# A change to a kernel

A Trainium2 kernel in raw Bass. Each change is traced through the code before it is run; then its result is given, and at the end why.

## The inputs

From the reference program:

~~~python
D_MODEL = 1024
BATCH = 1
SEQ = 512
DEPTH = 2
CHUNK = 64
Q_BLOCK = 128
D_MIX = D_MODEL
N_GROUPS = 4
GROUP_WIDTH = D_MIX // N_GROUPS
HEAD_DIM = 64
GROUP_HEADS = GROUP_WIDTH // HEAD_DIM
MLA_Q_LORA = D_MODEL // 4
MLA_KV_LORA = D_MODEL // 8
MLA_NOPE = HEAD_DIM
MLA_ROPE = HEAD_DIM // 2
MLA_V = HEAD_DIM
ROPE_BASE = 10000.0
DIFF_QK = HEAD_DIM // 2
IDX_HEADS = 8
IDX_DIM = 32
TOPK_MAX = 256
CONV_WIDTH = 3
NUM_BUCKETS = 32
MAX_DISTANCE = 128
N_BIAS_HEADS = 2 * GROUP_HEADS + GROUP_HEADS
NORM_EPS = 1e-6
NEG = -1e30
IN_COLS = sum(w for _, w in IN_SPLITS)
DEPTH_2 = 1
MIX_WIDTH = D_MODEL
N_HEADS = MIX_WIDTH // HEAD_DIM
N_HEADS_B = N_HEADS // 4
N_HEADS_A = N_HEADS - N_HEADS_B
WIDTH_A = N_HEADS_A * HEAD_DIM
WIDTH_B = N_HEADS_B * HEAD_DIM
DILATED_PATTERNS = ((128, 1), (512, 4), (2048, 16))
DIL_BLOCK = 128
MOBA_BLOCK = 256
MOBA_TOPK = 3
MOBA_QCHUNK = 64
N_MEM = 256
CROSS_HEADS = 4
CROSS_HEAD_DIM = D_MODEL // CROSS_HEADS
REL_BUCKETS = 32
def setup_inputs(seed=0):
    out = dict(first_inputs(seed))
    for name, value in second_inputs(seed + 1).items():
        if name != "x":
            out[name + "_2"] = value
    return out
def setup_inputs(seed=0):
    import zlib
    import numpy as np
    out = dict(_drawn_inputs(seed))
    spreads = {}
    factors = {'mla_qa_g': 8.0,
     'mla_kva_g': 7.48,
     'g_out_b_2': 3.321,
     'g_cross_2': 8.0,
     'g_mem_2': 8.0,
     'g_ffn2_2': 3.751}
    for name, (base, spread) in spreads.items():
        noise = np.random.default_rng([zlib.crc32(name.encode()), seed]).standard_normal(out[name].shape)
        drawn = base * np.exp(spread * noise) if base else spread * noise
        out[name] = __import__('jax').numpy.asarray(drawn.astype(out[name].dtype))
    for name, factor in factors.items():
        out[name] = (out[name] * factor).astype(out[name].dtype)
    return out
~~~

## The kernel

This version passes the check below. Parts that the changes do not touch are left out, as marked.

~~~python
from contextlib import ExitStack
import numpy as np
import concourse.bass as bass
from concourse import mybir
P = 128
S = 512
D = 1024
KC = D // P
NT = S // P
NQB = S // P
DEPTH = 2
CHUNK = 64
# ... lines 13 to 16 left out
HD = 64
EPS = 1e-6
NEG = 1e30
TAKEN = -3e38
RING = 4
SLOT = 8 * P
LAYER_SLOTS = 44
# ... lines 24 to 26 left out
P_NORM, P_QA, P_KVA, P_SUBLN, P_CONV, P_LINIT, P_LCOMP, P_LAM = 0, 8, 10, 11, 12, 18, 19, 20
N_PAR = P_LAM + 4 * 32
G_FFN1, G_MIX, G_OUT, G_CROSS, G_MEM, G_FFN2, G_FINAL, G_FIRST = range(0, 64, 8)
N_GAIN = 64
ARENA = 27304
FW = 640
N_B1, N_B2 = 12, 16
B2_EARLY = 9
F32 = mybir.dt.float32
F32R = mybir.dt.float32r
# ... lines 37 to 43 stand in the diff
TAKE = ("QI0", "QI1", "KI", "KR", "CQ0", "CQ1", "CKV", "BQ0", "BK0", "VT0", "BQ1", "BK1", "VT1", "UK", "UV", "UQ",
        "GT0", "GT1", "GT2", "GT3", "DB0", "VT2", "DB1", "VT3", "SQ0", "SK0", "SQ1", "SK1", "DC0", "DC1",
# ... lines 46 to 49 left out
JOBS = ("QI0", "QI1", "KI", "KR", "CQ0", "CQ1", "CKV", "BQ0", "BK0", "VT0") + tuple(n for n in FILLERS if n[:2] not in ("VN", "UK", "UV")) \
# ... lines 51 to 58 left out
RAW = tuple(SLOT_OF[name] for name in ("UK", "UV", "UQ"))
LAYER_SPLIT = LAYER_SLOTS - len(RAW)
# ... lines 61 to 80 left out
GROUP_B = 2
# ... lines 82 to 120 left out
def split_no(n):
    return SPLIT_NO[n]
def low_no(n):
    return sum(on_pool(m) == on_pool(n) for m in SPLITS if m < n)
def half_of(n):
    return split_no(n) % 2
# ... lines 127 to 133 left out
IDX_AT = ((0, 0), (0, 4), (1, 0), (1, 4), (2, 0), (2, 4))
LATENT_AT = ((2, 5), (2, 7), (3, 1))
# ... lines 136 to 141 stand in the diff
def step_qb(s):
    return QB_ORDER[s // 2 % 4 if s < B_STEPS else s % 4]
# ... lines 144 to 232 left out
R_NORM, R_LATENT, R_SUBLN, LAYER_ROOTS = 0, 1, 2, 3
R_FIRST, R_MIX, R_MEM, R_HEADS, R_CROSS, R_FFN2, R_FINAL = range(DEPTH * LAYER_ROOTS, DEPTH * LAYER_ROOTS + 7)
N_FIRST, N_MIX, N_CROSS, N_FFN2, N_FINAL = range(DEPTH, DEPTH + 5)
# ... lines 236 to 246 left out
def rounded(ap):
    return ap.bitcast(F32R)
def build(nc, x, wstream, params, gains, tab1, tab2, hot1, hot2, rope, ident_in, mem, lines1, lines2, out):
    ctx = ExitStack()
    with ctx:
# ... lines 252 to 259 left out
        def sem(name):
            return ctx.enter_context(nc.semaphore(name))
        def bank(name):
            return ctx.enter_context(nc.psum_tensor(name, [P, S], F32))
        proj = [bank("proj0"), bank("proj1")]
        score = [bank("score0"), bank("score1")]
        turned = [bank("turned0"), bank("turned1")]
        opsum = [bank("o0"), bank("o1")]
        ring = sb("ring", [P, RING, SLOT])
        wlo = over("wlo", "ring", [P, RING, SLOT])
        whi = sb("whi", [P, 2, SLOT])
        xT = sb("xT", [P, KC, S])
        hhi = sb("hhi", [P, KC, S])
        hlo = sb("hlo", [P, KC, S])
# ... lines 274 to 276 left out
        ident = sb("ident", [P, P])
        ones = sb("ones", [P, P])
        prob = sb("prob", [P, 4, S])
        sq = prob
        pT = sb("pT", [P, 4, S])
# ... lines 282 to 287 left out
        par = sb("par", [P, N_PAR])
        gain = sb("gain", [P, N_GAIN])
# ... lines 290 to 292 left out
        ms = sb("ms", [P, 16])
# ... lines 294 to 334 left out
        xnat = view(NT, D)
        linebuf, hotbuf, tabbuf = view(2, FW), view(2, FW), view(2, 16)
# ... lines 337 to 354 left out
        onat = view(NT, D)
# ... lines 356 to 359 left out
        wload = [sem(f"wload{s}") for s in range(RING)]
# ... lines 361 to 367 stand in the diff
        bias1_masked, zero2_set, gain2_ready = sem("bias1_masked"), sem("zero2_set"), sem("gain2_ready")
        job_done = sem("job_done")
        job_free = [sem("job_free0"), sem("job_free1")]
        sq_ready, sq_added, sum_done = sem("sq_ready"), sem("sq_added"), sem("sum_done")
        mean_ready, root_ready = sem("mean_ready"), sem("root_ready")
        spread_ready, spread_done = sem("spread_ready"), sem("spread_done")
# ... lines 374 to 376 left out
        hh_ready, h_ready = sem("hh_ready"), sem("h_ready")
# ... lines 378 to 392 left out
        wi_turned, wi_copied = sem("wi_turned"), sem("wi_copied")
# ... lines 394 to 399 stand in the diff
        rrow_step = sem("rrow_step")
# ... lines 401 to 427 left out
        spread = [tmp[:, :, :].rearrange("p a b -> p (a b)").rearrange("p (a b) -> p a b", b=P),
# ... lines 429 to 431 left out
        def bank_of(name):
            return (PRE_JOBS + JOB[name]) % 2
        def uses(L, name):
            return L * (LAYER_JOBS // 2) + (PRE_JOBS + JOB[name]) // 2
        def wait_out(eng, L, *names):
            for b in range(2):
                last = max((JOB[name] for name in names if bank_of(name) == b), default=None)
                if last is not None:
                    eng.wait_ge(job_free[b], uses(L, JOBS[last]) + 1)
        def wait_out2(eng, *jobs):
            for j in jobs:
                eng.wait_ge(job_free[j % 2], j // 2 + 1)
        def slot_used(eng, n):
            for at, j0, parts in ((FFN1_AT, FFN1_JOB, 0), (FFN2_AT, FFN2_JOB, 2 * KC)):
                if at <= n < at + 2 * FC:
                    eng.wait_ge(job_done, j0 + n - at + 1)
                    return
                m = n - at - 2 * FC
                if 0 <= m < 3 * KC:
                    if m % 3 < 2:
                        eng.wait_ge(part_done, parts + m // 3 * 2 + m % 3 + 1)
                    else:
                        eng.wait_ge(job_done, j0 + 2 * FC + m // 3 + 1)
                    return
            name = MIX_TAKE[n - PAIR_AT]
            if name in V_FIRST:
                eng.wait_ge(kv_part, V_FIRST.index(name) + 1)
            else:
# ... lines 460 to 479 stand in the diff
            def load(n, s):
                src = wstream[n] if isinstance(n, int) else wstream[bass.ds(n, 1)].rearrange("a p n -> p (a n)")
                sp.dma_start(ring[:, s, :], src).then_inc(wload[s], 16)
            with sp.Fori(0, DEPTH) as L:
                for i in range(LAYER_SLOTS):
                    sp.wait_ge(job_done, layer_job(L, JOBS[SLOT_JOB[i]]) + 1)
                    to = i + RING
                    load(L * LAYER_SLOTS + (TAKE_FROM[to] if to < LAYER_SLOTS else to), i % RING)
            def load_v(n):
# ... lines 489 to 491 left out
                sp.dma_start(ring[:, n % RING, :].rearrange("p (b n) -> p b n", b=2), src).then_inc(wload[n % RING], 16)
# ... lines 493 to 511 left out
            sp.wait_ge(job_done, FFN1_JOB + FFN_JOBS)
            load_bias2(range(B2_EARLY, N_B2))
            sp.dma_start(memnat, mem.rearrange("(t p) d -> p t d", p=P)).then_inc(mem_loaded, 16)
            load2(PAIR_AT, FFN2_AT)
            load_ffn(FFN2_AT, FFN2_JOB)
            for n in range(8):
                t, half = n // 2, n % 2
                sp.wait_ge(onat_ready[half], t + 1)
                sp.dma_start(out[t * P:(t + 1) * P, half * S:(half + 1) * S], onat[:, t, half * S:(half + 1) * S])\
                    .then_inc(out_saved, 16)
            sp.wait_ge(out_saved, 16 * 8)
        @block.gpsimd
        def _(pool):
# ... lines 525 to 529 left out
            pool.memset(halves[HD:P, 1:2], 1.0).then_inc(ones_set, 1)
            def root(n):
# ... lines 532 to 538 stand in the diff
            def add_square(ready, count, c):
                pool.wait_ge(sq_ready, ready + 1)
                if c > 1:
                    pool.wait_ge(sq_added, count - 1)
                pool.tensor_tensor(sq[:, 3, :], sq[:, 0, :] if c == 1 else sq[:, 3, :], sq_last if c == KC - 1 else sq[:, c % 3, :],
# ... lines 544 to 552 stand in the diff
            pool.wait_ge(bias1_loaded, 16 * (N_B1 + 1))
            pool.wait_ge(bias1_masked, 1)
            pool.memset(bias1[0:CHUNK, :, 0:CHUNK], NEG).then_inc(bias1_masked, 1)
            pool.wait_ge(bias1_masked, 2)
            def layer(L):
# ... lines 558 to 564 stand in the diff
                prepare_after("KI")
                prepare_after("KR")
# ... lines 567 to 574 left out
                pool.wait_ge(mean_ready, L * 2 + 2)
# ... lines 576 to 580 left out
                for h in range(4):
                    pool.tensor_tensor(kA[rows, h, :], krope[rows, 0, :], krope[rows, 1, :], ALU.add).then_inc(kA_ready, 1)
# ... lines 583 to 602 left out
                def c_bias(a):
# ... lines 604 to 610 left out
                    pool.tensor_tensor(cbias[:, n % 4, 0:width(qb)], index[:, qb - 1, 0:width(qb)],
                                       rising(bias1[:, 8 + 2 * pair + h, :], width(qb)), ALU.add).then_inc(cbias_ready, 1)
                for s in range(FILL_STEPS):
# ... lines 614 to 624 left out
                    for a in (2 * s + 4, 2 * s + 5):
                        if a in cbias_users:
# ... lines 627 to 633 stand in the diff
                    if c > 1:
                        pool.wait_ge(sqg_added, L * (KC - 2) + (c - 1))
                    pool.tensor_tensor(sqg[0], sqg[0], sqg_of(c), ALU.add).then_inc(sqg_added, 1)
            with pool.Fori(0, DEPTH - 1) as L:
# ... lines 638 to 642 left out
            pool.wait_ge(mean_ready, SPREAD_NO[R_FIRST] + 1)
            root(2 * NT)
            add_squares(N_MIX)
            norm_root(SPREAD_NO[R_MIX])
            pool.wait_ge(job_done, FFN1_JOB + FFN_JOBS)
            pool.memset(bias2[:, N_B2, :], 0.0).then_inc(zero2_set, 1)
# ... lines 649 to 655 stand in the diff
                if s - 2 in O2_STEP and O2_STEP[s - 2] == GROUP_B - 1:
                    pool.wait_ge(o2sq_ready, GROUP_B)
                    pool.tensor_tensor(o2sqB[:, 0, :], o2sqB[:, 0, :], o2sqB[:, 1, :], ALU.add).then_inc(o2B_added, 1)
                if s - 2 in O2_STEP and O2_STEP[s - 2] > GROUP_B:
# ... lines 660 to 663 left out
                    pool.tensor_tensor(o2sq[:, 0, :], o2sq[:, 0, :], o2sq[:, 1, :], ALU.add).then_inc(o2sq_added, 1)
# ... lines 665 to 669 left out
            pool.wait_ge(mean_ready, SPREAD_NO[R_HEADS] + 1)
            root(2 * NT)
            add_squares(N_CROSS)
            norm_root(SPREAD_NO[R_CROSS])
            add_squares(N_FFN2)
            norm_root(SPREAD_NO[R_FFN2])
            add_squares(N_FINAL)
            norm_root(len(SPREAD_NO) + 2 * DEPTH)
# ... lines 678 to 684 stand in the diff
                        pe.wait_ge(job_free[j % 2], j // 2)
# ... lines 686 to 699 stand in the diff
                n = w.shape[1]
                for t in range(blocks):
                    mm = pe.matmul(to[:, col + n * t:col + n * (t + 1)], chunk[:, t * P:(t + 1) * P], w,
# ... lines 703 to 709 stand in the diff
                    mm = pe.matmul(to[row0:row0 + rows, t * P:(t + 1) * P], ones[:, 0:rows], factors[:, t, :],
                                   start=True, stop=True)
                return mm
            def norm_spread(r):
                pe.wait_ge(spread_ready, r + 1)
                spread_roots(turned[1], spread[0]).then_inc(spread_done, 1)
            def products(b, s, h, blocks, hi, lo, rhs, first=True, last=True, there=None):
                for n, k in enumerate(blocks):
                    if there is not None:
                        there(k)
                    cols = slice(k % 8 * P, (k % 8 + 1) * P)
                    for p, (w, v) in enumerate(((whi[:, h, cols], hi), (whi[:, h, cols], lo), (wlo[:, s, cols], hi))):
                        mm = pe.matmul(b, rounded(w), rounded(rhs(v, k)), start=(first and n == 0 and p == 0),
                                       stop=(last and n == len(blocks) - 1 and p == 2))
# ... lines 724 to 730 stand in the diff
                    if on_pool(i):
                        pe.wait_ge(pool_lo_ready, L * POOL_LOWS + (low_no(i) + 1))
                    else:
                        pe.wait_ge(lo_ready, L * (LAYER_SPLIT - POOL_LOWS) + (low_no(i) + 1))
                def h_there(k):
                    if k == SUM_CHUNK:
                        norm_sum(L)
                    pe.wait_ge(h_ready, L * KC + (k + 1))
# ... lines 739 to 747 left out
                def in_job(name, there=None):
                    for k in range(KC):
                        in_chunk(name, k, there)
                def raw_slot(name):
                    i = SLOT_OF[name]
                    pe.wait_ge(wload[i % RING], L * (16 * LAYER_SLOTS // RING) + 16 * (i // RING + 1))
# ... lines 754 to 763 left out
                def turn_w(k):
                    if k == 4:
                        wait_out(pe, L, "KR")
                        for t in range(NT):
                            mm = pe.matmul(opsum[0][:, 8 * t:8 * (t + 1)], wT[:, t * P:(t + 1) * P], ident[0:8, 0:8],
                                           start=True, stop=True)
# ... lines 770 to 779 stand in the diff
                    if n == 0:
                        pe.wait_ge(idx_lo_ready, L * 3 + 3)
# ... lines 782 to 823 left out
                def up_v(half):
                    w, b = raw_slot("UV"), opsum[1]
                    pe.wait_ge(up_out, L * 4 + 2 + half)
                    for t in range(2):
                        tok = (2 * half + t) * P
# ... lines 829 to 957 left out
            def bank2(j):
                pe.wait_ge(job_free[j % 2], j // 2)
                return proj[j % 2]
            def job2(j, n, hi, lo, there=None):
                b = bank2(j)
                pe.wait_ge(pool_lo_ready if on_pool(n) else lo_ready, low_no(n) + 1)
                products(b[:, :], n % RING, half_of(n), range(KC), hi, lo, chunk_of, there=there).then_inc(job_done, 1)
            def h_there(norm):
                def there(k):
                    if norm == N_FIRST and k == 1:
# ... lines 968 to 974 stand in the diff
                    if norm != N_FIRST and k == SUM_CHUNK:
                        norm_sum(norm)
                    pe.wait_ge(h_ready, H_OF[norm] * KC + k + 1)
                return there
            def spread_there(r):
                def there(k):
                    if k == (SPREAD_CHUNK if r != R_FIRST else SPREAD_CHUNK + 1):
                        norm_spread(r)
                        if r == R_FIRST:
                            spread_roots(turned[0], spread[0][:, NT:2 * NT, :]).then_inc(R1_ready, 1)
                return there
            def ffn(j0, n0, norm, r):
                s0 = low_no(n0)
                def up_jobs(i, first=False):
                    for s in range(4):
                        j = j0 + s
                        pe.wait_ge(job_free[j % 2], i * 2 + j // 2)
                        pe.wait_ge(lo_ready, i * 4 + (s0 + s + 1))
# ... lines 993 to 1020 left out
            def kv_chunk(name, k):
# ... lines 1022 to 1029 left out
                if n < KC:
                    cols = slice(k * P, (k + 1) * P)
# ... lines 1032 to 1034 left out
                else:
                    u, t = n % 2, k // 4
                    kk, tok = 4 * u + k % 4, slice(t * P, (t + 1) * P)
# ... lines 1038 to 1227 left out
            for n in range(8):
                t, half = n // 2, n % 2
# ... lines 1230 to 1238 stand in the diff
                for c in range(4):
                    if t == 0:
                        pe.wait_ge(xg_ready, 4 * half + c + 1)
                    mm = pe.transpose(final_bank[n][:, c * P:(c + 1) * P], yT[:, 4 * half + c, t * P:(t + 1) * P], ident[:, :])
                mm.then_inc(final_turned, 1)
# ... lines 1244 to 1262 stand in the diff
            def make_high(s, h, half=None):
                if half is None:
                    high(ring[:, s, :], whi[:, h, :], hi_ready)
                elif half == 0:
                    act.activation(rounded(whi[:, h, 0:SLOT // 2]), ring[:, s, 0:SLOT // 2], ACT.Copy)
                else:
                    high(ring[:, s, SLOT // 2:SLOT], whi[:, h, SLOT // 2:SLOT], hi_ready)
            def make_high2(n, half=None):
                if half != 1:
                    act.wait_ge(wload[n % RING], 16 * (n // RING + 1))
                    slot_used(act, half_before(n))
                make_high(n % RING, half_of(n), half)
            def high_h(c, gain_ap):
                high(xT[:, c, :], hhi[:, c, :], hh_ready, gain_ap)
            def copy_R(spreads):
                act.wait_ge(spread_done, spreads)
                act.activation(R[:, :], turned[1][:, :], ACT.Copy).then_inc(R_ready, 1)
            def softmax_exp(n, i, W, total=None):
                act.wait_ge(min_ready, n)
                act.activation(prob[:, i, 0:W], prob[:, i, 0:W], ACT.Exp, bias=negmax[:, i:i + 1], scale=-1.0,
                               accum_out=rowsum[:, i:i + 1] if total is None else total).then_inc(exp_ready, 1)
            def copy_turned(g, W, turns, pvs):
                act.wait_ge(turn_done, turns)
# ... lines 1286 to 1310 stand in the diff
                def prepare_after(name):
                    for i in PREP.get(name, ()):
                        act.wait_ge(wload[i % RING], L * (16 * LAYER_SLOTS // RING) + 16 * (i // RING + 1))
                        before = max(k for k in range(i) if k not in RAW and k % 2 == i % 2)
                        act.wait_ge(job_done, layer_job(L, JOBS[SLOT_JOB[before]]) + 1)
                        make_high(i % RING, i % 2)
# ... lines 1317 to 1322 stand in the diff
                    wait_out(act, L, name)
                    high(qidxT[:, n, :] if n < 2 else kidxT, idx_hi[:, n, :], idx_hi_ready)
                prepare_after("KR")
                wait_out(act, L, "KR")
                act.activation(krope[HD:HD + 32, 1, :], krope[HD + 32:P, 1, :], ACT.Copy).then_inc(krope_moved, 1)
                act.wait_ge(wi_turned, L + 1)
                act.activation(widx[:, :, :].rearrange("p t h -> p (t h)"), opsum[0][:, 0:8 * NT], ACT.Copy).then_inc(wi_copied, 1)
                prepare_after("CQ0")
                def square_latent(n):
                    wait_out(act, L, LATENTS[n])
                    act.activation(sq[:, n, :], cqn[:, n, :] if n < 2 else ckvn, ACT.Square).then_inc(latsq_ready, 1)
# ... lines 1334 to 1394 left out
                for s in range(LAST_STEP):
# ... lines 1396 to 1432 left out
                    for c in Y_ORDER:
# ... lines 1434 to 1440 stand in the diff
                    if c == 0:
                        act.wait_ge(gnext_ready, L + 1)
                    wait_out(act, L, f"OUT{c}")
                    square(L + 1, c)
                    high_h(c, gnext[:, c:c + 1])
# ... lines 1446 to 1449 left out
            act.wait_ge(wload[1], 16 * (FFN1_AT // RING + 1))
# ... lines 1451 to 1453 left out
            def ffn(j0, n0, f, norm):
                def up_jobs(i):
                    for s in range(2):
                        j = j0 + 2 * s
                        prepare_up(i, 2 * s)
                        act.wait_ge(job_free[j % 2], i * 2 + (j // 2 + 1))
# ... lines 1460 to 1536 left out
            def square_heads(p):
# ... lines 1538 to 1540 left out
                to = o2sqB[:, p, :] if p < GROUP_B else sq[:, 0, :] if p == KC - 1 else o2sq[:, min(p - GROUP_B, 1), :]
# ... lines 1542 to 1617 left out
        def _(dve):
            def make_low(s, h, count):
                dve.wait_ge(hi_ready, count)
                dve.tensor_tensor(rounded(wlo[:, s, :]), ring[:, s, :], whi[:, h, :], ALU.subtract).then_inc(lo_ready, 1)
            def make_low2(n):
                make_low(n % RING, half_of(n), split_no(n) + 1)
            def low_h(h8, c, gain_ap):
                dve.wait_ge(hh_ready, h8 + (c + 1))
                dve.scalar_tensor_tensor(rounded(hlo[:, c, :]), xT[:, c, :], gain_ap, hhi[:, c, :], ALU.mult, ALU.subtract)\
                    .then_inc(h_ready, 1)
            def low_y(count, c, high=yhi2):
                dve.wait_ge(y_hi, count)
                dve.tensor_tensor(rounded(ylo[:, c, :]), yT[:, c, :], high[:, c, :], ALU.subtract).then_inc(y_ready, 1)
            def mean_squares(src, parts):
                for to, src_at, n, size in parts:
                    ins = dve.tensor_scalar(ms[:, to:to + n], src[:, src_at:src_at + n], 1.0 / size, EPS, ALU.mult, ALU.add)
                return ins
            def spread_diag(r, to, columns):
                dve.wait_ge(root_ready, r + 1)
                for i, c in enumerate(columns):
                    ins = dve.tensor_scalar(to[:, i, :], ident[:, :], ms[:, c:c + 1], None, ALU.mult)
# ... lines 1639 to 1645 stand in the diff
                dve.wait_ge(score_done, n)
                if free_after is not None:
                    dve.wait_ge(turn_done, free_after)
            def row_min(i, W, src, bias):
                dve.tensor_tensor_reduce(prob[:, i, 0:W], src[:, 0:W], bias, 1.0, 3e38, ALU.add, ALU.min,
                                         negmax[:, i:i + 1]).then_inc(min_ready, 1)
            def residual(j_done, j, c, scale):
                dve.wait_ge(job_done, j_done)
                dve.scalar_tensor_tensor(xT[:, c, :], proj[j % 2][:, :], scale, xT[:, c, :], ALU.mult, ALU.add)\
                    .then_inc(job_free[j % 2], 1)
            def scaled(dst, src, factors, scale=1.0):
# ... lines 1657 to 1676 stand in the diff
                            make_low(i % RING, i % 2, L * LAYER_SPLIT + (split_no(i) + 1))
                def take(name):
                    dve.wait_ge(job_done, layer_job(L, name) + 1)
# ... lines 1680 to 1686 stand in the diff
                                             par[:, a:a + 32], par[:, a + 32:a + 64], 1.0, 0.0,
                                             ALU.mult, ALU.add, lam[:, i:i + 1]).then_inc(lam_step, 1)
                dve.wait_ge(R_ready, L + 1)
                def low_idx(n):
                    src = qidxT[:, n, :] if n < 2 else kidxT
                    dve.wait_ge(idx_hi_ready, L * 3 + (n + 1))
                    dve.tensor_tensor(rounded(idx_lo[:, n, :]), src, idx_hi[:, n, :], ALU.subtract).then_inc(idx_lo_ready, 1)
# ... lines 1694 to 1702 left out
                scaled(krope[HD + 32:P, 1, :], src[HD + 32:P, :], R[HD + 32:P, :]).then_inc(job_free[bank_of("KR")], 1)
# ... lines 1704 to 1888 left out
                def next_gain():
                    dve.wait_ge(par_loaded, L * 16 + 32)
                    dve.tensor_scalar(last[:, :], par[:, P_LCOMP:P_LCOMP + 1], 0.0, None, ALU.is_equal).then_inc(last_ready, 1)
# ... lines 1892 to 1897 stand in the diff
                        next_gain()
# ... lines 1899 to 1901 left out
                    low_h(L * KC + KC, c, gnext[:, c:c + 1])
            def gain_of(g0):
                return lambda c: gain[:, g0 + c:g0 + c + 1]
            def ffn(j0, n0, f, next_norm):
                s0 = split_no(n0)
                def up_jobs(i, first=False):
                    for s in range(2):
# ... lines 1909 to 1911 left out
                        scaled(tmp[:, s, :], proj[j % 2][:, :], R[:, :]).then_inc(job_free[j % 2], 1)
# ... lines 1913 to 2104 left out
            for s in range(CROSS_STEPS + 4):
# ... lines 2106 to 2110 left out
                if s < CROSS_STEPS:
                    for a in (2 * s, 2 * s + 1):
                        scores_there(SM2 + 64 + a + 1, GR2 + 64 + a - 3)
                        row_min(a % 4, MEM, score[a % 2], bias2[:, N_B2, 0:MEM])
# ... lines 2115 to 2117 left out
                    after_cq(c)
            out_jobs("CO", CO_AT, N_FFN2, G_FFN2)
# ... lines 2120 to 2126 stand in the diff
                dve.wait_ge(final_turned, 2 * t + 2)
                dve.tensor_scalar(onat[:, t, S:2 * S], final_bank[2 * t + 1][:, :], ms[:, t:t + 1], None, ALU.mult)\
# ... lines 2129 to 2135 left out
    both = _blocks(gu).reshape(2, FC, P, SLOT).transpose(1, 0, 2, 3).reshape(2 * FC, P, SLOT)
    d = _pad(_blocks(down), 3 * SLOT).reshape(KC, P, 3, SLOT).transpose(0, 2, 1, 3).reshape(3 * KC, P, SLOT)
    return [both, d]
def _layer_slots(w_in, w_uq, w_ukv, w_out):
# ... lines 2140 to 2148 left out
    cols = [p["c_qidx"]] + [p["c_kidx"]] * 4 + [_pad(p["c_widx"], HD), kr, swap]
# ... lines 2150 to 2172 left out
def _one_hot(buckets):
    hot = np.zeros((34, FW), np.float32)
    hot[buckets, np.arange(FW - 1)] = 1.0
    return hot
def kernel(**inputs):
# ... lines 2178 to 2193 left out
    params = np.zeros((DEPTH + 1, P, N_PAR), np.float32)
    for l in range(DEPTH):
# ... lines 2196 to 2199 left out
        params[l, :, P_SUBLN] = np.tile(a["diff_subln_g"][l], 2)
# ... lines 2201 to 2203 left out
    gains = np.concatenate([_columns(v) for v in (
# ... lines 2205 to 2229 left out
~~~

## The check

Each version is built for the chip and then run in the instruction-level simulator with its race detector on. The run must end, and the outputs must be finite and agree with the reference within bounds. A version can fail by a data race, a semaphore race, a deadlock, NaN or inf, wrong values, a read of memory that it has not written, or a refusal by the build. The simulator fills memory that was never written with NaN and refuses most reads of bytes that still belong to an earlier tile.

## Change 1, to the kernel above

~~~diff
--- before.py
+++ after.py
@@ -37,7 +37,7 @@
 ALU = mybir.AluOpType
 ACT = mybir.ActivationFunctionType
 BIAS_JOB, XT_JOB = 0, 4
-PRE_JOBS = 12
+PRE_JOBS = 6
 STREAM = ("QI0", "QI1", "KI", "KR", "CQ0", "CQ1", "CKV", "BQ0", "BQ1", "BK0", "BK1", "SQ0", "SQ1", "SK0", "SK1",
           "VT0", "VT1", "VT2", "VT3", "GT0", "GT1", "GT2", "GT3", "UQ", "UK", "UV", "GT4", "GT5", "GT6", "GT7",
           "DB0", "DB1", "DC0", "DC1", "DH0", "DH1") + tuple(f"OUT{c}" for c in range(KC))
@@ -136,6 +136,7 @@
 IDX_OF = [[4 * m + g for m, (job, k) in enumerate(IDX_AT) if job == i for g in range(4)] for i in range(len(IDX_JOBS))]
 LAYER_SM, LAYER_GR, LAYER_PAIRS = 64, 48, 6
 SUM_CHUNK, SPREAD_CHUNK = 5, 3
+LOW_LAG = 4
 STEPS, B_STEPS, C_STEP = 32, 16, 24
 FILL_STEPS = STEPS + 2
 QB_ORDER = (0, 3, 1, 2)
@@ -361,7 +362,9 @@
         hi_ready = sem("hi_ready")
         lo_ready, pool_lo_ready = sem("lo_ready"), sem("pool_lo_ready")
         part_done = sem("part_done")
-        x_loaded, consts_loaded, par_loaded = sem("x_loaded"), sem("consts_loaded"), sem("par_loaded")
+        x_loaded = [sem(f"x_loaded{t}") for t in range(NT)]
+        ident_loaded, gain_loaded, par_loaded = sem("ident_loaded"), sem("gain_loaded"), sem("par_loaded")
+        xsq_ready, xt_done, xt_out, xt_out2 = sem("xsq_ready"), sem("xt_done"), sem("xt_out"), sem("xt_out2")
         tab_loaded = [sem("tab1_loaded"), sem("tab2_loaded")]
         ones_set, line_saved = sem("ones_set"), sem("line_saved")
         bias1_loaded, bias2_loaded, mem_loaded = sem("bias1_loaded"), sem("bias2_loaded"), sem("mem_loaded")
@@ -394,6 +397,7 @@
         v_turned, v_copied = sem("v_turned"), sem("v_copied")
         idx_bank = (score[0], score[1], opsum[0], opsum[1])
         V_BANK = (opsum[1], opsum[1], opsum[0], opsum[1])
+        x_bank = (proj[0], proj[1], turned[0], turned[1], score[0], score[1], opsum[0], opsum[1])
         score_done = sem("score_done")
         min_ready, exp_ready = sem("min_ready"), sem("exp_ready")
         rrow_ready, scaled_ready = sem("rrow_ready"), sem("scaled_ready")
@@ -460,20 +464,27 @@
                 eng.wait_ge(job_done, MIX_JOB[name] + 1)
         final_bank = [proj[FINAL_JOB % 2], proj[1 - FINAL_JOB % 2], score[0], score[1], opsum[0], opsum[1], turned[1],
                       proj[FINAL_JOB % 2]]
+        def x_turned(eng, c):
+            if c < 2:
+                eng.wait_ge(job_done, XT_JOB + c + 1)
+            else:
+                eng.wait_ge(xt_done, c - 1)
         block = ctx.enter_context(nc.Block())
         @block.sync
         def _(sp):
             for n, (tab, hot, heads) in enumerate(((tab1, hot1, N_B1), (tab2, hot2, N_B2))):
                 sp.dma_start(tabbuf[0:34, n, 0:heads], tab).then_inc(tab_loaded[n], 16)
-                sp.dma_start(hotbuf[0:34, n, :], hot).then_inc(tab_loaded[n], 16)
-            sp.wait_ge(x_loaded, 16 * NT)
+                sp.dma_start(hotbuf[0:32, n, :], hot[0:32, :]).then_inc(tab_loaded[n], 16)
+                sp.dma_start(hotbuf[32:34, n, :], hot[32:34, :]).then_inc(tab_loaded[n], 16)
             for s in range(RING):
+                sp.wait_ge(x_loaded[min(s + 1, NT - 1)], 16)
                 sp.dma_start(ring[:, s, :], wstream[s]).then_inc(wload[s], 16)
             for n, (heads, lines) in enumerate(((N_B1, lines1), (N_B2, lines2))):
                 wait_out2(sp, BIAS_JOB + 2 * n, BIAS_JOB + 2 * n + 1)
                 sp.dma_start(lines, linebuf[0:heads, n, :]).then_inc(line_saved, 16)
             sp.wait_ge(line_saved, 32)
-            sp.wait_ge(job_done, PRE_JOBS)
+            sp.wait_ge(xt_done, KC - 2)
+            sp.wait_ge(xsq_ready, NT)
             for h in range(N_B1):
                 sp.dma_start(bias1[:, h, :], bass.AP(lines1.tensor, h * FW, [[1, P], [1, S]])).then_inc(bias1_loaded, 16)
             sp.dma_start(ropes[HD:HD + 32, :, :], rope).then_inc(bias1_loaded, 16)
@@ -532,7 +543,7 @@
                 pool.tensor_tensor(ms[:, 0:n], ms[:, 0:n], mhalf[:, 0:n], ALU.pow).then_inc(root_ready, 1)
             def make_low(s, h, count):
                 pool.wait_ge(hi_ready, count)
-                pool.tensor_tensor(rounded(wlo[:, s, :]), ring[:, s, :], whi[:, h, :], ALU.subtract).then_inc(pool_lo_ready, 1)
+                return pool.tensor_tensor(rounded(wlo[:, s, :]), ring[:, s, :], whi[:, h, :], ALU.subtract)
             def norm_root(count):
                 pool.wait_ge(mean_ready, count + 1)
                 root(NT)
@@ -544,9 +555,9 @@
                                    ALU.add).then_inc(sq_added, 1)
             def add_squares(n):
                 for c in range(1, KC if n < N_FINAL else KC - 1):
-                    add_square(n * KC + c, n * (KC - 1) + c, c)
+                    add_square((n - 1) * KC + c, (n - 1) * (KC - 1) + c, c)
             pool.wait_ge(ones_set, 5)
-            add_squares(0)
+            make_low(0, 0, 1).then_inc(lo_ready, 1)
             norm_root(0)
             pool.wait_ge(job_done, PRE_JOBS)
             pool.memset(bias1[:, N_B1, :], 0.0).then_inc(bias1_masked, 1)
@@ -558,7 +569,7 @@
                 def prepare_after(name):
                     for i in PREP.get(name, ()):
                         if on_pool(i):
-                            make_low(i % RING, i % 2, L * LAYER_SPLIT + (split_no(i) + 1))
+                            make_low(i % RING, i % 2, L * LAYER_SPLIT + (split_no(i) + 1)).then_inc(pool_lo_ready, 1)
                 def after_low(i):
                     pool.wait_ge(pool_lo_ready, L * POOL_LOWS + (low_no(i) + 1))
                 rows = slice(HD, HD + 32)
@@ -627,7 +638,7 @@
                             c_bias(a)
             def add_both(L):
                 for c in range(1, KC):
-                    add_square(L * KC + (KC + c), L * (KC - 1) + (KC - 1 + c), c)
+                    add_square(L * KC + c, L * (KC - 1) + c, c)
                     if c == KC - 1:
                         return
                     pool.wait_ge(sqg_ready, L * (KC - 1) + (c + 1))
@@ -649,7 +660,7 @@
             def mix_low(name):
                 if name in MIX_PREP and on_pool(MIX_PREP[name]):
                     n = MIX_PREP[name]
-                    make_low(n % RING, half_of(n), split_no(n) + 1)
+                    make_low(n % RING, half_of(n), split_no(n) + 1).then_inc(pool_lo_ready, 1)
             for name in MIX_ORDER[:3]:
                 mix_low(name)
             for s in range(MIX_FILLED):
@@ -678,7 +689,7 @@
         @block.tensor
         def _(pe):
             for n, heads in enumerate((N_B1, N_B2)):
-                pe.wait_ge(tab_loaded[n], 32)
+                pe.wait_ge(tab_loaded[n], 48)
                 for half in range(2):
                     j = BIAS_JOB + 2 * n + half
                     if j >= 2:
@@ -686,14 +697,15 @@
                     pe.matmul(proj[j % 2][0:heads, 0:FW // 2], tabbuf[0:34, n, 0:heads],
                               hotbuf[0:34, n, half * (FW // 2):(half + 1) * (FW // 2)], start=True, stop=True)\
                         .then_inc(job_done, 1)
-            pe.wait_ge(consts_loaded, 16 * 2)
-            pe.wait_ge(x_loaded, 16 * NT)
-            for c in range(KC):
-                j = XT_JOB + c
-                pe.wait_ge(job_free[j % 2], j // 2)
-                for t in range(NT):
-                    mm = pe.transpose(proj[j % 2][:, t * P:(t + 1) * P], xnat[:, t, c * P:(c + 1) * P], ident[:, :])
-                mm.then_inc(job_done, 1)
+            pe.wait_ge(ident_loaded, 16)
+            for tok in range(NT):
+                pe.wait_ge(x_loaded[tok], 16)
+                for c in range(KC):
+                    if tok == 0 and c < 2:
+                        pe.wait_ge(job_free[c], XT_JOB // 2)
+                    mm = pe.transpose(x_bank[c][:, tok * P:(tok + 1) * P], xnat[:, tok, c * P:(c + 1) * P], ident[:, :])
+                    if tok == NT - 1:
+                        mm.then_inc(job_done if c < 2 else xt_done, 1)
             pe.wait_ge(ones_set, 5)
             def add_squares(to, col, chunk, first=False, blocks=NT, weights=None):
                 w = ones[:, 0:1] if weights is None else weights
@@ -703,7 +715,7 @@
                                    start=(first and t == 0), stop=False, skip_group_check=True)
                 return mm
             def norm_sum(n):
-                pe.wait_ge(sq_added, n * (KC - 1) + (KC - 1))
+                pe.wait_ge(sq_added, (n - 1) * (KC - 1) + (KC - 1))
                 add_squares(turned[0], 0, sq[:, 3, :], True).then_inc(sum_done, 1)
             def spread_roots(to, factors, rows=P, row0=0, blocks=NT):
                 for t in range(blocks):
@@ -724,7 +736,22 @@
                 return mm
             def chunk_of(v, k):
                 return v[:, k, :]
-            with pe.Fori(0, DEPTH) as L:
+            def first_job(b):
+                pe.wait_ge(job_free[0], XT_JOB // 2 + 1)
+                for k in range(KC + LOW_LAG):
+                    if k < KC:
+                        cols = slice(k * P, (k + 1) * P)
+                        pe.wait_ge(h_ready, k + 1)
+                        for v in (hhi, hlo):
+                            pe.matmul(b, rounded(whi[:, 0, cols]), rounded(v[:, k, :]), start=(k == 0 and v is hhi), stop=False)
+                    if k == LOW_LAG:
+                        pe.wait_ge(lo_ready, 1)
+                    if k >= LOW_LAG:
+                        n = k - LOW_LAG
+                        mm = pe.matmul(b, rounded(wlo[:, 0, n * P:(n + 1) * P]), rounded(hhi[:, n, :]), start=False,
+                                       stop=(n == KC - 1))
+                mm.then_inc(job_done, 1)
+            for L in range(DEPTH):
                 def bank_free(name):
                     pe.wait_ge(job_free[bank_of(name)], uses(L, name))
                 def parts_ready(i):
@@ -770,10 +797,18 @@
                         mm.then_inc(wi_turned, 1)
                 def spread_there(k):
                     if k == SPREAD_CHUNK:
+                        if L == 0:
+                            pe.wait_ge(xt_out, 1)
                         norm_spread(L * LAYER_ROOTS + R_NORM)
-                in_job("QI0", h_there)
+                if L == 0:
+                    first_job(proj[bank_of("QI0")][:, :])
+                else:
+                    in_job("QI0", h_there)
                 in_job("QI1", spread_there)
                 in_job("KI")
+                if L == 0:
+                    pe.wait_ge(xt_out, 2)
+                    pe.wait_ge(xt_out2, 4)
                 in_job("KR")
                 in_job("CQ0", turn_w)
                 def idx_quad(n):
@@ -968,7 +1003,7 @@
                         pe.wait_ge(sqg_added, DEPTH * (KC - 2))
                         add_squares(turned[0], NT, sqg[0], True)
                     if norm == N_FIRST and k == SUM_CHUNK:
-                        pe.wait_ge(sq_added, norm * (KC - 1) + (KC - 1))
+                        pe.wait_ge(sq_added, (norm - 1) * (KC - 1) + (KC - 1))
                         add_squares(turned[0], 0, sq[:, 3, :]).then_inc(sum_done, 1)
                         pe.wait_ge(sqg_ready, DEPTH * (KC - 1) + 1)
                         add_squares(turned[0], NT, sqg_of(KC - 1)).then_inc(sumg_done, 1)
@@ -1230,9 +1265,9 @@
                 if n < 2:
                     bank2(FINAL_JOB + n)
                 if n == 1:
-                    pe.wait_ge(sq_added, N_FINAL * (KC - 1) + (KC - 2))
+                    pe.wait_ge(sq_added, (N_FINAL - 1) * (KC - 1) + (KC - 2))
                     add_squares(turned[0], 0, sq[:, 3, :], True)
-                    pe.wait_ge(sq_ready, N_FINAL * KC + KC)
+                    pe.wait_ge(sq_ready, (N_FINAL - 1) * KC + KC)
                     add_squares(turned[0], 0, sq_last).then_inc(sum_done, 1)
                 if n == 7:
                     pe.wait_ge(onat_ready[0], 1)
@@ -1244,19 +1279,25 @@
         @block.scalar
         def _(act):
             for t in range(NT):
-                act.dma_start(xnat[:, t, :], x[t * P:(t + 1) * P, :]).then_inc(x_loaded, 16)
-            act.dma_start(ident[:, :], ident_in).then_inc(consts_loaded, 16)
-            act.dma_start(gain[:, :], gains).then_inc(consts_loaded, 16)
+                act.dma_start(xnat[:, t, :], x[t * P:(t + 1) * P, :]).then_inc(x_loaded[t], 16)
+                if t == 0:
+                    act.dma_start(ident[:, :], ident_in).then_inc(ident_loaded, 16)
             act.dma_start(par[:, :], params[0]).then_inc(par_loaded, 16)
+            act.dma_start(gain[:, :], gains).then_inc(gain_loaded, 16)
+            def square_x(tok):
+                act.wait_ge(x_loaded[tok], 16)
+                to = (prob, pT)[tok // 2][:, tok % 2 * 2:tok % 2 * 2 + 2, :].rearrange("p a b -> p (a b)")
+                act.activation(to, xnat[:, tok, :], ACT.Square, accum_out=ms[:, tok:tok + 1]).then_inc(xsq_ready, 1)
             for n, heads in enumerate((N_B1, N_B2)):
                 for half in range(2):
                     j = BIAS_JOB + 2 * n + half
                     act.wait_ge(job_done, j + 1)
                     act.activation(linebuf[0:heads, n, half * (FW // 2):(half + 1) * (FW // 2)],
                                    proj[j % 2][0:heads, 0:FW // 2], ACT.Copy, scale=-1.0).then_inc(job_free[j % 2], 1)
+                square_x(n)
             def square(n, c):
                 if 3 <= c < KC - 1:
-                    act.wait_ge(sq_added, n * (KC - 1) + max(1, c - 3))
+                    act.wait_ge(sq_added, (n - 1) * (KC - 1) + max(1, c - 3))
                 act.activation(sq[:, c % 3, :] if c < KC - 1 else sq_last, xT[:, c, :], ACT.Square).then_inc(sq_ready, 1)
             def high(src, dst, ready, scale=1.0):
                 act.activation(rounded(dst), src, ACT.Copy, scale=scale).then_inc(ready, 1)
@@ -1286,25 +1327,21 @@
                 if pvs is not None:
                     act.wait_ge(pv_done, pvs)
                 act.activation(pT[:, g % 4, 0:W], turned[g % 2][:, 0:W], ACT.Copy).then_inc(turn_out, 1)
+            square_x(2)
+            square_x(3)
             act.wait_ge(wload[0], 16)
             make_high(0, 0)
             act.wait_ge(par_loaded, 16)
             for c in range(KC):
-                wait_out2(act, XT_JOB + c)
-                high_h(c, par[:, P_NORM + c:P_NORM + c + 1])
-                if c < 3:
-                    square(0, c)
-                elif c in (4, 6):
-                    square(0, c // 2 + 1)
-            for c in range(5, KC):
-                square(0, c)
+                x_turned(act, c)
+                high(x_bank[c][:, :], hhi[:, c, :], hh_ready, par[:, P_NORM + c:P_NORM + c + 1])
             def square_first(L, c):
                 if c >= 4:
                     act.wait_ge(sqg_added, L * (KC - 2) + (c - 3))
                 act.activation(sqg_of(c), xT[:, c, :], ACT.Square, scale=gain[:, G_FIRST + c:G_FIRST + c + 1])\
                     .then_inc(sqg_ready, 1)
-            act.wait_ge(gain2_ready, 1)
-            with act.Fori(0, DEPTH) as L:
+            act.wait_ge(gain_loaded, 16)
+            for L in range(DEPTH):
                 def take(name):
                     act.wait_ge(job_done, layer_job(L, name) + 1)
                     return proj[bank_of(name)]
@@ -1317,6 +1354,9 @@
                 act.wait_ge(wload[1], L * (16 * LAYER_SLOTS // RING) + 16)
                 act.wait_ge(job_done, layer_job(L, "QI0"))
                 make_high(1, 1)
+                if L == 0:
+                    for c in range(4, KC):
+                        act.activation(xT[:, c, :], x_bank[c][:, :], ACT.Copy).then_inc(xt_out2, 1)
                 copy_R(L * 2 + 1)
                 for n, name in enumerate(("QI0", "QI1", "KI")):
                     prepare_after(name)
@@ -1434,7 +1474,7 @@
                         if Y_HIGH[c] == s:
                             high_y(c)
                 act.wait_ge(y_done, L * 4 + 4)
-                act.dma_start(par[:, :], params[bass.ds(L + 1, 1)].rearrange("a p n -> p (a n)")).then_inc(par_loaded, 16)
+                act.dma_start(par[:, :], params[L + 1]).then_inc(par_loaded, 16)
                 for c in range(KC):
                     if c < KC - 1:
                         prepare_after(f"OUT{c}")
@@ -1639,7 +1679,7 @@
                 return ins
             def norm(n, r, second):
                 second()
-                dve.wait_ge(sum_done, n + 1)
+                dve.wait_ge(sum_done, n)
                 mean_squares(turned[0], ((0, 0, NT, D),)).then_inc(mean_ready, 1)
                 spread_diag(r, spread[0], range(NT)).then_inc(spread_ready, 1)
             def scores_there(n, free_after):
@@ -1657,20 +1697,26 @@
                 if scale == 1.0:
                     return dve.tensor_tensor(dst, src, factors, ALU.mult)
                 return dve.scalar_tensor_tensor(dst, src, scale, factors, ALU.mult, ALU.mult)
-            dve.wait_ge(par_loaded, 16)
-            for c in range(KC + 3):
-                if c < KC:
-                    j = XT_JOB + c
-                    dve.wait_ge(job_done, j + 1)
-                    dve.tensor_copy(xT[:, c, :], proj[j % 2][:, :]).then_inc(job_free[j % 2], 1)
-                if c == 2:
-                    make_low(0, 0, 1)
-                if c > 2:
-                    low_h(0, c - 3, par[:, P_NORM + c - 3:P_NORM + c - 2])
-            dve.wait_ge(consts_loaded, 16 * 2)
+            def copy_x(c):
+                x_turned(dve, c)
+                return dve.tensor_copy(xT[:, c, :], x_bank[c][:, :])
+            dve.wait_ge(xsq_ready, NT)
+            dve.tensor_scalar(ms[:, 0:NT], ms[:, 0:NT], 1.0 / D, EPS, ALU.mult, ALU.add).then_inc(mean_ready, 1)
+            copy_x(0).then_inc(job_free[0], 1)
+            for c in range(KC):
+                dve.wait_ge(hh_ready, c + 1)
+                dve.scalar_tensor_tensor(rounded(hlo[:, c, :]), x_bank[c][:, :], par[:, P_NORM + c:P_NORM + c + 1], hhi[:, c, :],
+                                         ALU.mult, ALU.subtract).then_inc(h_ready, 1)
+            copy_x(1).then_inc(job_free[1], 1)
+            dve.wait_ge(lo_ready, 1)
+            make_low(1, 1, 2)
+            copy_x(3).then_inc(xt_out, 1)
+            spread_diag(R_NORM, spread[0], range(NT)).then_inc(spread_ready, 1)
+            copy_x(2).then_inc(xt_out, 1)
+            dve.wait_ge(gain_loaded, 16)
             dve.tensor_tensor(gain2[:, :], gain[:, G_FIRST:G_FIRST + KC], gain[:, G_FFN1:G_FFN1 + KC], ALU.mult)\
                 .then_inc(gain2_ready, 1)
-            with dve.Fori(0, DEPTH) as L:
+            for L in range(DEPTH):
                 def prepare_after(name):
                     for i in PREP.get(name, ()):
                         if not on_pool(i):
@@ -1680,7 +1726,8 @@
                     return proj[bank_of(name)]
                 def out_of(name, dst, scale=1.0):
                     scaled(dst, take(name)[:, :], R[:, :], scale).then_inc(job_free[bank_of(name)], 1)
-                norm(L, L * LAYER_ROOTS + R_NORM, lambda: make_low(1, 1, L * LAYER_SPLIT + 2))
+                if L > 0:
+                    norm(L, L * LAYER_ROOTS + R_NORM, lambda: make_low(1, 1, L * LAYER_SPLIT + 2))
                 for i in range(2):
                     a = P_LAM + 64 * i
                     dve.tensor_tensor_reduce(lamtmp[:, 32 * i:32 * i + 32],
@@ -1892,6 +1939,9 @@
                     dve.wait_ge(last_ready, L + 1)
                     dve.scalar_tensor_tensor(gnext[:, :], gain2[:, :], last[:, :], par[:, P_NORM:P_NORM + KC], ALU.mult, ALU.add)\
                         .then_inc(gnext_ready, 1)
+                if L == 0:
+                    dve.wait_ge(gain2_ready, 1)
+                    dve.wait_ge(xt_out2, 4)
                 for c in range(KC):
                     residual(layer_job(L, f"OUT{c}") + 1, PRE_JOBS + J_OUT + c, c, 0.5)
                     if c == 0:
@@ -2120,7 +2170,7 @@
             norm(N_FFN2, R_FFN2, lambda: make_low2(FFN2_AT + 1))
             dve.wait_ge(R_ready, DEPTH + 5)
             ffn(FFN2_JOB, FFN2_AT, 1, N_FINAL)
-            dve.wait_ge(sum_done, N_FINAL + 1)
+            dve.wait_ge(sum_done, N_FINAL)
             mean_squares(turned[0], ((0, 0, NT, D),)).then_inc(mean_ready, 1)
             dve.wait_ge(root_ready, R_FINAL + 1)
             for t in range(NT):
~~~

### Trace

1. Hunks in order.
 - `PRE_JOBS` goes 12 to 6, and `LOW_LAG = 4` is new.
 - `x_loaded` becomes four semaphores. `consts_loaded` splits into `ident_loaded` and `gain_loaded`. `xsq_ready`, `xt_done`, `xt_out`, `xt_out2` are new. `x_bank` names all eight PSUM banks.
 - Sync splits each `hotbuf` load, paces the ring loads and changes the wait before `bias1`.
 - Pool makes the low part of slot 0, drops `add_squares(0)` and lowers the square counts by one norm.
 - PE waits for 48, transposes token by token into `x_bank`, adds `first_job`, unrolls the layer loop and guards the banks.
 - ACT squares `xnat` into `prob`/`pT` with sums in `ms`, makes `hhi` from PSUM and copies chunks 4 to 7 to `xT`.
 - DVE forms the first mean, `hlo` from PSUM, copies chunks 0 to 3, skips `norm` at L=0 and lowers `sum_done` waits.

2. Do job numbers still fit? Bias jobs are 0..3, and transposes c=0,1 are jobs 4,5, so `job_done` is 6 = `PRE_JOBS`. `job_free[0]` gets two increments from ACT (jobs 0,2) and one from `copy_x(0)`, making 3. `job_free[1]` likewise gets 3 with `copy_x(1)`. `uses(0,"QI0")` is 6//2 = 3, and `first_job` waits for `XT_JOB // 2 + 1` = 3. The parity of `PRE_JOBS` is unchanged, so QI0 is still on proj[0] and QI1 on proj[1]. DVE's increment follows `job_done` 5, which follows PE's wait for `job_free[0]` 2, so increments by two engines are ordered.

3. Table loads: three DMAs of 16 per table make 48, and `pe.wait_ge(tab_loaded[n], 48)` needs all of them. Rows 0..31 and 32..33 cover the 34 rows read.

4. Transposes. For tok 0 and c<2 PE waits `job_free[c]` >= 2, so ACT has read the bias results in proj. Each token waits its own `x_loaded[tok]`, and `ident_loaded` 16 comes first. At tok 3, c=0,1 bump `job_done` and c=2..7 bump `xt_done` to 6. `x_turned(c)` waits c-1: 1 for c=2, 6 for c=7. The PE page gives matmuls in-order completion, so these counts cover the earlier tokens.

5. Can the arena be overwritten while `xnat` is read? Sync waits `line_saved` 32, `xt_done` 6 and `xsq_ready` 4, so every transpose and square is over before the `bias1` loads. Pool only waits `job_done` 6 before `pool.memset(bias1[:, N_B1, :], 0.0)`, and six transposes of tok 3 may still be reading `xnat`. The placement of `bias1` is in left-out lines. If it shares the base of `xnat`, its row 12 is floats 6144..6655, while `xnat` takes 0..4095, `linebuf` 4096..5375 and `hotbuf` 5376..6655. Row 12 then meets only `hotbuf`, read by jobs 0..3, which `job_done` 6 covers. Any other base cannot be checked here, so this stays a risk without a printed fault.

6. Squares. `square_x(tok)` writes two rows of 512, which match the 1024 of `xnat[:, tok, :]`: prob 0..1, prob 2..3, pT 0..1, pT 2..3. `ms` columns 0..3 get the sums. DVE waits `xsq_ready` 4, scales by 1/1024 and adds EPS, then bumps `mean_ready` to 1. Pool's `norm_root(0)` waits 1 and bumps `root_ready`, for which `spread_diag` waits. The later `mean_ready` L*2+2 keeps its base.

7. Operands of the first h. ACT waits `par_loaded` before the highs. DVE lost that wait, but its first read of `par` follows `hh_ready` 1, which ACT raises later than the wait. DVE's read of `ident` follows `x_turned`, hence PE's `ident_loaded`. The `hlo` instruction has one PSUM input, `x_bank[c]`, and SBUF `hhi`, within the limit of one PSUM tensor in the Trainium skill's PSUM page.

8. `first_job` by hand. At k=0 it waits `h_ready` 1, so ACT and DVE have both read x_bank[0], and `job_free[0]` 3 covers the `xT` copy; overwriting proj[0] is safe. `whi[:, 0]` was written by ACT before `hh_ready` 1. At k=4 it waits `lo_ready` 1 and does n=0; k=7 gives n=3; k=8..11 give n=4..7 and the last stops the group. Three products per chunk, one start: the sum is whole.

9. `lo_ready` now has two incrementers. Pool gives 1 for slot 0; DVE does `dve.wait_ge(lo_ready, 1)` before `make_low(1, 1, 2)`. No DVE increment can stand in for Pool's, and later counts equal the old ones.

10. Is there a cycle? QI1 needs `lo_ready` 2, from DVE after `hi_ready` 2. ACT raises that after `wload[1]` and `job_done` >= `layer_job(0,"QI0")`, which by the job count is 6, already met by the transposes. `norm_spread` needs `xt_out` 1 and `spread_ready` 1; DVE reaches both from Pool's root without QI1. `copy_R(1)` comes after ACT's four copies. Nothing loops back.

11. Bank reuse. `norm_spread` writes turned[1] = x_bank[3]; `copy_x(3)` is the first `xt_out` increment, so value 1 closes it. Before KR, `xt_out` 2 covers turned[0] and `xt_out2` 4 covers score and opsum; `turn_w` first writes opsum[0] in CQ0, after that. `xT` is complete: DVE writes 0..3, ACT 4..7, and `residual` follows `xt_out2` 4.

12. Do ACT and DVE read one bank together? `copy_x(0)` and ACT's high of c=0 both wait only for job 5, plus unrelated counts. ACT's copies of banks 4..7 may also meet DVE's `hlo` reads. The skill's PSUM page counts overlapping reads by these two engines in one bank and quadrant as a collision on hardware. Both are reads, so bytes do not conflict; whether the simulator flags reads against reads is not printed. This is the sharpest exposed access.

13. Square counts. Norm 1 now starts at zero: ACT `square(1, c)` raises `sq_ready` 1..8, Pool's `add_both(0)` waits c+1, and `sq_added` reaches 7, PE's `norm_sum(1)` wait. `sum_done` is then 1, and `norm(1)` waits 1. N_FIRST=2 waits 14 and then raises `sum_done` to 2; N_FINAL=6 uses 5*7+6, 5*8+8 and `sum_done` 6. All drop by one norm together.

14. Unrolled loops. `params[L + 1]` takes 1 and 2 from three layers. Sync and Pool keep `Fori`, with the same semaphore formulas apart from the square counts. `gain_loaded` 16 stands before ACT's loop and DVE's `gain2`, and DVE waits `gain2_ready` before the OUT loop.

15. The counts, banks and values hold together. The riskiest new write is `first_job` into proj[0], closed by `pe.wait_ge(h_ready, k + 1)`. What remains against a pass is concurrent reads of one bank (a) and the unseen place of `bias1` (b), both of which would show as a race. Forecast: a pass, with a race as the alternative.

Verdict before the run: it passes the check (chance of passing: 64 in 100).

### Result

The version failed with a data race.

~~~text
PsumBankConflict: PSUM bank conflict (core 0): Activation READ(proj0) and the earlier DVE READ(proj0) both use PSUM bank 0, partitions 0-31, and nothing orders them: the earlier instruction is DVE instruction #2 and engine Activation is only synchronized with DVE instructions through #0.
Prior Instruction I-11682 : DVE TensorCopy wait:S[job_done]>=5 out=[dt.float32@xT_set:[[4096, 128], [1, 512]]] in=[dt.float32@proj0_set:[[512, 128], [1, 512]]]  update:S[job_free0]++1
Current Instruction I-9199 : ACT Activation wait:S[job_done]>=5 out=[dt.float32r@hhi_set:[[4096, 128], [1, 512]]] in=[dt.float32@proj0_set:[[512, 128], [1, 512]], 0, dt.float32@par_set:[[148, 128], [1, 1]], 0] func=ActivationFunctionType.Copy  update:S[hh_ready]++1
~~~

## Trying a fix

Step 12 found it: the prior instruction is DVE's `copy_x(0)`, the current one ACT's first `high`, both after `job_done` 5 on `proj0`. `copy_x(0)` needs `hh_ready` 1. ACT's copies of banks 4 to 7, also named there, need `h_ready` c + 1.

~~~diff
--- before.py
+++ after.py
@@ -1357,4 +1357,5 @@
                 if L == 0:
                     for c in range(4, KC):
+                        act.wait_ge(h_ready, c + 1)
                         act.activation(xT[:, c, :], x_bank[c][:, :], ACT.Copy).then_inc(xt_out2, 1)
                 copy_R(L * 2 + 1)
@@ -1703,4 +1704,5 @@
             dve.wait_ge(xsq_ready, NT)
             dve.tensor_scalar(ms[:, 0:NT], ms[:, 0:NT], 1.0 / D, EPS, ALU.mult, ALU.add).then_inc(mean_ready, 1)
+            dve.wait_ge(hh_ready, 1)
             copy_x(0).then_inc(job_free[0], 1)
             for c in range(KC):
~~~

`hh_ready` 1 ends ACT's read of proj0 before DVE's copy, and `h_ready` 5 to 8 ends DVE's `hlo` reads before ACT's copies. ACT raises all eight `hh_ready` counts before its new waits, so no cycle forms, and no count changes. DVE's copies of banks 1, 3 and 2 already follow `hh_ready` 8. The remaining risk is a hidden fault, chiefly Pool's `bias1` memset after `job_done` 6 at an unprinted address. A pass is likelier than not. Chance of passing: 70 in 100.

The patched version passed the check.

The pass confirms that the two waits suffice for the check; it does not show that the ACT wait was needed, since no run tried either wait alone, and the patched version was not run on a chip. Each wait names the exact count that ends the other engine's read, so the patch cures the fault. It gives up the overlap of `copy_x(0)` with ACT's first `high`. `copy_x(0)` could also stand after the c=0 `hlo` instruction, where that order already holds.

## Why change 1 failed

The Trainium skill's PSUM page decides the case: two engines that access one bank and quadrant at the same time collide even when both only read. It measured `PSUM_COLLISION` for such ScalarE and VectorE reads, mostly with wrong data; whether these reads overlap at a chip's timings was not run. Before the change ACT's highs read `xT` in SBUF, after `wait_out2(act, XT_JOB + c)` had waited for DVE's copy out of PSUM.

The trace in hindsight. Step 12 named both pairs and cited the collision rule, then left them open: "Both are reads, so bytes do not conflict; whether the simulator flags reads against reads is not printed." The rule it had just cited covers reads against reads, so the missing order was enough to forecast a failure.

Step 15 then said that "The counts, banks and values hold together" and kept the conflict only as an alternative to a pass. That does not hold for the banks: the `first_job` write is closed by waits, the shared read by none.

Step 5 spent its arithmetic on an assumed base for `bias1`. The patched version leaves that memset and its wait alone and passed, so no fault that the check reports is shown there. Recounted, the job, square and `sum_done` totals of steps 2, 4 and 13 hold.

To carry over. When a change makes ACT and DVE read tiles straight from PSUM instead of an SBUF copy, check for each bank and quadrant that waits, direct or through other engines, order the two engines' accesses, reads against reads included. Two waits on the same producer count order neither reader after the other.
